# A change to a kernel

A Trainium2 kernel in raw Bass. Each change is traced through the code before it is run; then its result is given, and at the end why.

## The inputs

From the reference program:

~~~python
D_MODEL = 1024
BATCH = 1
SEQ = 256
DEPTH = 1
GRID_W = 64
CTX_LEN = 256
N_MIXERS = 2
MIXER_GDN = 0
MIXER_POOL = 1
N_DIRS = 2
GDN_HEADS = 8
GDN_HEAD_DIM = 128
GDN_KEY_DIM = GDN_HEADS * GDN_HEAD_DIM
GDN_VALUE_DIM = GDN_HEADS * GDN_HEAD_DIM
GDN_QKV_DIM = 2 * GDN_KEY_DIM + GDN_VALUE_DIM
GDN_AB_DIM = N_DIRS * 2 * GDN_HEADS
GDN_PROJ_DIM = GDN_QKV_DIM + GDN_VALUE_DIM + GDN_AB_DIM
CONV_W = 5
CHUNK = 64
POOL_WINDOWS = (2, 4, 8, 16)
POOL_GROUPS = len(POOL_WINDOWS)
POOL_GROUP_DIM = D_MODEL // POOL_GROUPS
N_EXPERTS = 16
EC_CAPACITY_FACTOR = 2
D_EXPERT = 2048
N_MOD = 6
RMS_EPS = 1e-6
DEPTH_2 = 2
Q_BLOCK = 128
D_RNN = 1024
N_RNN_BLOCKS = 8
RNN_BLOCK = D_RNN // N_RNN_BLOCKS
CONV_WIDTH = 4
LRU_C = 8.0
N_HEADS = 16
HEAD_DIM = 64
D_ATTN = N_HEADS * HEAD_DIM
D_FF = 2816
EPS = 1e-6
N_BRANCH = 2
OFF_LRU_X = 0
OFF_LRU_G = OFF_LRU_X + D_RNN
OFF_Q = OFF_LRU_G + D_RNN
OFF_K = OFF_Q + D_ATTN
OFF_V = OFF_K + D_ATTN
OFF_F = OFF_V + D_ATTN
def setup_inputs(seed=0):
    out = dict(first_inputs(seed))
    for name, value in second_inputs(seed + 1).items():
        if name != "x":
            out[name + "_2"] = value
    return out
def setup_inputs(seed=0):
    import zlib
    import numpy as np
    out = dict(_drawn_inputs(seed))
    spreads = {}
    factors = {'ctx': 4.091,
     'c_ctx': 8.0,
     'b_mod': 2.801,
     'norm_mix_g': 8.0,
     'norm_ffn_g': 8.0,
     'gdn_o_gain': 8.0,
     'g_ffn1_2': 4.462,
     'g_mix_2': 4.825,
     'b_gate_2': 8.0,
     'conv_b_2': 2.822,
     'b_a_2': 26.841,
     'b_x_2': 8.0,
     'g_q_2': 8.0,
     'g_k_2': 8.0,
     'g_ffn2_2': 5.088}
    for name, (base, spread) in spreads.items():
        noise = np.random.default_rng([zlib.crc32(name.encode()), seed]).standard_normal(out[name].shape)
        drawn = base * np.exp(spread * noise) if base else spread * noise
        out[name] = __import__('jax').numpy.asarray(drawn.astype(out[name].dtype))
    for name, factor in factors.items():
        out[name] = (out[name] * factor).astype(out[name].dtype)
    return out
~~~

## The kernel

This version passes the check below. Parts that the changes do not touch are left out, as marked.

~~~python
import math
from contextlib import ExitStack
import concourse.bass as bass
from concourse import mybir
ALU = mybir.AluOpType
ACT = mybir.ActivationFunctionType
F32 = mybir.dt.float32
AX_X = mybir.AxisListType.X
P = 128
D = 1024
KC = D // P
T = 256
# ... lines 13 to 15 left out
EXPERTS = 16
# ... lines 17 to 19 left out
NRE = 10
SLAB = 4096
MOD_SLABS = 12
EARLY_MOD = 4
# ... lines 24 to 26 left out
AH = 16
# ... lines 28 to 42 left out
class Signals:
    def __init__(self, nc, ctx, stage, per_turn):
        self.per = per_turn
        self.sem = {n: ctx.enter_context(nc.semaphore(f"{stage}_{n}")) for n in per_turn}
# ... lines 47 to 55 left out
class Turns:
    def __init__(self, nc, ctx, stage, per_turn):
        self.per = per_turn
        self.sem = {n: ctx.enter_context(nc.semaphore(f"{stage}_{n}")) for n in per_turn}
# ... lines 60 to 68 left out
def first_block_mixer(nc, env, ctx, tiles):
    a = env.inputs
    def sb(name, shape):
        return tiles.enter_context(nc.sbuf_tensor(name, shape, F32))
# ... lines 73 to 133 left out
    fs_out = nc.dram_tensor("blocks_out", (4, 2, 64, 1024), F32, kind="Internal").ap()
    s_vec = ctx.enter_context(nc.semaphore("small_loaded"))
    s_x = ctx.enter_context(nc.semaphore("x_loaded"))
    s_ab = ctx.enter_context(nc.semaphore("ab_loaded"))
    s_mod = ctx.enter_context(nc.semaphore("w_mod_late_loaded"))
    s_w = [ctx.enter_context(nc.semaphore(f"w_head_{n}_loaded")) for n in "qkvz"]
    s_wo = [ctx.enter_context(nc.semaphore(f"w_out_{n}_loaded")) for n in range(2)]
    s_fsw = ctx.enter_context(nc.semaphore("blocks_written"))
    s_fsr = ctx.enter_context(nc.semaphore("blocks_read"))
    s_inw = ctx.enter_context(nc.semaphore("inverses_written"))
    s_xl = ctx.enter_context(nc.semaphore("x_blocks_loaded"))
    s_yl = ctx.enter_context(nc.semaphore("y_blocks_loaded"))
    s_h1 = ctx.enter_context(nc.semaphore("y_ps"))
    s_hp = ctx.enter_context(nc.semaphore("y_part_added"))
    rt = Turns(nc, ctx, "router", {"wrp_zero": 1, "c_ps": 1, "c_logits": 1, "mcoef": 1, "wrp": 1})
    early = tiles.enter_context(ExitStack())
# ... lines 150 to 154 left out
    hd = Turns(nc, ctx, "head", {
# ... lines 156 to 159 left out
    pr = Turns(nc, ctx, "pair", {
# ... lines 161 to 165 left out
    env.mix = pr
    env.oT = oT
    env.s_wo = s_wo
    env.s_h1 = s_h1
    env.s_hp = s_hp
    env.mixer_sems = [*rt.sem.values(), *hd.sem.values(), *pr.sem.values(), s_vec, s_x, s_ab, s_mod, *s_w, *s_wo, s_fsw, s_fsr, s_inw, s_xl, s_yl, s_h1, s_hp]
# ... lines 172 to 176 left out
    def blocks_loaded(eng, p, which):
        to, s_in, wide = ((X, s_xl, 2), (Y, s_yl, 4))[which]
        for d in range(2):
            src = fs_out[p, d if which == 0 else 1 - d, 32 * d:32 * d + 32].rearrange("(u b) (i j) -> b i u j", b=4, i=32)
            for b in range(4):
                at = b % wide * 32
                eng.dma_start(to[32 * b:32 * b + 32, 8 * d:8 * d + 8, at:at + 32], src[b]).then_inc(s_in, 16)
    def last_head(p):
        return min(2 * p + 3, HEADS - 1)
    def sync(sp):
        for n in (2, 3, 0, 1):
            src = a["ctx"] if n < 2 else a["x"]
            sp.dma_start(xrow[:, n, :], src[0, (n % 2) * P:(n % 2 + 1) * P, :]).then_inc(s_x, 16)
# ... lines 190 to 193 left out
        for name, n in rows:
            v = a[name]
            v = v if len(v.shape) == 1 else v.rearrange("a b -> (a b)")
# ... lines 197 to 216 left out
        def mod_slab(h):
            if h > 0:
                sp.wait_ge(hd.sem["mod_ps"], hd.at(h - 1, "mod_ps"))
            n = EARLY_MOD + h
            sp.dma_start(ring[:, 4, :].rearrange("p (k n) -> p k n", k=KC), w_mod[:, :, n * 512:(n + 1) * 512]).then_inc(s_mod, 16)
        def blocks_in(p):
            sp.wait_ge(hd.sem["A"], hd.at(2 * p + 1, "A"))
            if p == 1:
                for s in pre.sem.values():
                    sp.sem_clear(s)
# ... lines 227 to 244 left out
        for n in range(EARLY_MOD):
# ... lines 246 to 272 left out
    def tensor(pe):
# ... lines 274 to 279 left out
        def groups(out, n, slot):
            for k in range(KC):
                for q in range(4):
                    i = nc.tensor.matmul(out[32 * q:32 * q + 32, n * P:(n + 1) * P], cact[:, k, :], ring[:, slot, k * 512 + q * P:k * 512 + (q + 1) * P],
# ... lines 284 to 299 left out
        for n in range(EARLY_MOD):
            pe.wait_ge(env.full[n], 16)
            w = ring[:, n, :].rearrange("p (k n q c) -> p k q n c", k=2, n=4, q=4)
            for kk in range(2):
                for q in range(4):
                    i = nc.tensor.matmul(ps[4][32 * q:32 * q + 32, :], cact[:, 2 * n + kk, :], w[:, kk, q], start=(n == 0 and kk == 0), stop=(n == EARLY_MOD - 1 and kk == 1),
# ... lines 306 to 314 left out
        for n in range(EARLY_MOD):
# ... lines 316 to 439 left out
        def levels(p):
# ... lines 441 to 443 left out
            for hh in range(2):
                for t in range(4):
                    at = slice((hh * 4 + t) * 32, (hh * 4 + t + 1) * 32)
                    for n, (d, src, dst) in enumerate(((0, 1, 0), (0, 3, 2), (1, 0, 1), (1, 2, 3))):
                        u = unit(d, hh, t)
                        i = nc.tensor.matmul(ps[0][rows32(dst), at], A[rows32(src), par, u, cols32(dst)], Y[rows32(src), u, cols32(src)],
# ... lines 450 to 458 left out
            for hh in range(2):
                for t in range(4):
# ... lines 461 to 465 left out
                    for d, b, dst in ((0, 0, 1), (1, 3, 2)):
                        u = unit(d, hh, t)
                        i = nc.tensor.matmul(ps[1][rows32(dst), at], G32[rows32(b), hh * 4 + t, :], X[rows32(b), u, cols32(b % 2)],
# ... lines 469 to 475 left out
            for hh in range(2):
                for t in range(4):
                    at = slice((hh * 4 + t) * 64, (hh * 4 + t + 1) * 64)
                    for d, src, dst in ((0, hi, lo), (1, lo, hi)):
                        u = unit(d, hh, t)
                        i = nc.tensor.matmul(ps[0][dst, at], A[src, par, u, dst], Y[src, u, src], start=True, stop=True, skip_group_check=True)
# ... lines 482 to 589 left out
    def scalar(act):
# ... lines 591 to 603 left out
        act.wait_ge(env.slab_free, EARLY_MOD)
# ... lines 605 to 612 left out
        def tap(h, name, dst, bank, j, n):
            got(name + "_ps", h)
            w = 96 + 2 * 24 + j * 8 + h
            nc.scalar.activation(dst, ps[bank][:, 0:n], ACT.Copy, scale=vec[:, w:w + 1]).then_inc(hd.next(name + "tap"), 1)
# ... lines 617 to 953 left out
        unit_cols(0)
        for h in (1, 2, 3):
            head(h)
        for p in range(PAIRS):
            pair(p)
            h = 2 * p + 4
            if h < HEADS:
                head(h)
                head(h + 1)
            elif p == PAIRS - 2:
                for m in range(KC):
                    dve.wait_ge(s_h1, m // 2 * 2 + 2)
                    added(m).then_inc(s_hp, 1)
                nc.vector.scalar_tensor_tensor(env.mcoef[:], modT[:, 0, 32:40], 1.0, vec[:, 72:80], ALU.add, ALU.mult).then_inc(rt.next("mcoef"), 1)
                dve.wait_ge(rt.sem["mcoef"], 1)
                dve.wait_ge(rt.sem["wrp_zero"], 1)
                dve.wait_ge(s_ab, 16 * 5)
                nc.vector.tensor_tensor(env.wrp[:, :, 0:EXPERTS], env.wr, env.mcoef[:].unsqueeze(2).to_broadcast((P, KC, EXPERTS)), ALU.mult).then_inc(rt.next("wrp"), 1)
                dve.wait_ge(rt.sem["c_ps"], 1)
                nc.vector.tensor_copy(env.cvec[:], ps[3][:, 0:EXPERTS]).then_inc(rt.next("c_logits"), 1)
    def gpsimd(pool):
        nc.gpsimd.memset(cact[:], 0.0).then_inc(pre.next("zeroed"), 1)
        pool.wait_ge(env.slab_free, 2)
        nc.gpsimd.memset(env.wrp, 0.0).then_inc(rt.next("wrp_zero"), 1)
        nc.gpsimd.memset(Y, 0.0)
        nc.gpsimd.memset(X, 0.0).then_inc(pre.next("zeroed"), 1)
        pool.wait_ge(env.slab_free, EARLY_MOD)
        for p in range(PAIRS):
            if p:
                pool.wait_ge(s_inw, 32 * p)
            flat = R.rearrange("p i j -> p (i j)")
            nc.gpsimd.memset(flat, 0.0).then_inc(pr.next("r_zero"), 1)
            pool.wait_ge(s_fsr, 32 * (p + 1))
            pool.wait_ge(pr.sem["r_zero"], pr.at(p, "r_zero"))
            nc.gpsimd.tensor_copy(F[32:64], RT[32:64].rearrange("p i j -> p j i")).then_inc(pr.next("f_low"), 1)
            pool.wait_ge(pr.sem["f_low"], pr.at(p, "f_low", 1))
            nc.gpsimd.memset(flat[:, 0:1024:33], 1.0).then_inc(pr.next("fs"), 1)
            for j in range(31):
                m, n = 31 - j, j + 1
                pool.wait_ge(pr.sem["fs"], pr.at(p, "fs", 2 * j + 1))
                t = outer[:, 0:m * n].rearrange("p (m n) -> p m n", m=m)
                nc.gpsimd.tensor_tensor(t, F[:, j + 1:, j:j + 1].to_broadcast((64, m, n)), R[:, j:j + 1, 0:n].to_broadcast((64, m, n)), ALU.mult).then_inc(pr.next("fs"), 1)
                pool.wait_ge(pr.sem["fs"], pr.at(p, "fs", 2 * j + 2))
                i = nc.gpsimd.tensor_tensor(R[:, j + 1:, 0:n], R[:, j + 1:, 0:n], t, ALU.subtract)
                if j < 30:
                    i.then_inc(pr.next("fs"), 1)
                else:
                    i.then_inc(pr.next("f_low"), 1)
            pool.wait_ge(pr.sem["f_low"], pr.at(p, "f_low"))
            nc.gpsimd.tensor_copy(RT, R.rearrange("p i j -> p j i")).then_inc(pr.next("inverses"), 1)
    def close():
        pre.close(1)
        rt.close(1)
        hd.close(HEADS)
        pr.close(PAIRS)
    return (sync, tensor, scalar, vector, gpsimd), close
GATE_UP_DOWN = (("g", 0), ("u", 0), ("g", 1), ("u", 1), ("g", 2), ("u", 2), ("g", 3), ("u", 3),
                ("d", 0), ("d", 1), ("d", 2), ("d", 3))
EXPERT_SLABS = len(GATE_UP_DOWN)
def slabs_through(kind, j):
    return EARLY_MOD + GATE_UP_DOWN.index((kind, j)) + 1
def expert_slab(env, e, i):
# ... lines 1016 to 1021 stand in the diff
def first_block_moe(nc, env, ctx, tiles):
    a = env.inputs
    def sb(name, shape):
        return tiles.enter_context(nc.sbuf_tensor(name, shape, F32))
    const, ring, ps, hT, modT, vec = env.const, env.ring, env.ps, env.hT, env.modT, env.vec
    ident = const[:, C_ID, :]
    ones = const[:, C_ONES, :]
    G = 4
    GC = D // G
    utok = sb("u_token_major", [P, NT, D])
    gain = sb("chosen_gain_shift", [P, 2, 4, 2])
    more = sb("slab_ring_more", [P, NRE - NR, SLAB])
    LAG = 4
    beats = sb("beaten_then_hidden", [P, LAG * (T + P)])
    late = beats[:].rearrange("p (e t) -> p e t", e=LAG)[:, :, 0:T]
    early = beats[:].rearrange("p (e t) -> p e t", e=LAG)[:, :, T:T + P]
    junk = beats[:, 0:512]
    ssq = sb("norm_sums", [P, 2, NT])
    rn = sb("norm_scale", [P, 3, NT])
    lgT = sb("logits_grouped", [P, T])
    lg = sb("logits", [P, NT, EXPERTS])
    aff = sb("affinity", [P, NT, EXPERTS])
    mx = sb("aff_stats", [P, 3, NT])
    cnt = sb("rank_counts", [P, 2, NT, EXPERTS])
    pick = sb("one_hot", [P, NT, EXPERTS, CAP])
    pickg = sb("one_hot_of_group", [P, NT, 4 * CAP])
    gsel = sb("one_hot_gated_rep", [P, NT, G, CAP])
    gpT = lgT
    xg = sb("chosen_xT", [P, 2, KC, 4 * CAP])
    sg = beats[:, 0:512]
    hid = beats[:, 0:512]
    hidT = beats[:, 512:1024].rearrange("p (c s) -> p c s", c=4)
    ys = beats[:, 1024:1024 + GC]
    pre = Signals(nc, ctx, "moe_pre", {n: 0 for n in (
        "h1", "late_ps", "utok_ps", "lgT", "lg_ps", "m_sq", "m_root", "m_self", "m_max", "m_exp", "m_aff", "utok_out",
        "rank_rows_ps", "ranks", "beat_ps", "zeroed", "picked", "xs_ps", "xs_out", "xs_out_a", "m_h2", "rows_zero")})
    ex = Signals(nc, ctx, "expert", {"gsel": EXPERTS, "gpT_ps": EXPERTS, "gpT": EXPERTS, "silu_gate_done": EXPERTS, "hidden": EXPERTS, "hidT_ps": EXPERTS, "hidT": EXPERTS,
                                     "y_out": EXPERTS, "comb_ps": EXPERTS, "pickg": EXPERTS // 4 - 1, "xg_ps": EXPERTS // 2 - 2, "xg": EXPERTS // 2 - 2, "lvecs_ps": 1, "lvecs": 1})
    s_rows = ctx.enter_context(nc.semaphore("layer_rows_loaded"))
    env.m_h2 = pre.sem["m_h2"]
    env.lvecs = ex.sem["lvecs"]
    ROW_BANK = (5, 6, 7, 0, 1, 2, 3, 4)
    def freed(q, i):
        return EARLY_MOD + q * EXPERT_SLABS + i
    def slot_of(s):
        return ring[:, s, :] if s < NR else more[:, s - NR, :]
    def first_bank(k):
        return ps[(6, 7, 0, 1)[k // 2]][:, (k % 2) * P:(k % 2 + 1) * P]
    def late_bank(m):
        return ps[4 + m % 4][:, (m // 4) * T:(m // 4 + 1) * T]
    def layer_rows():
        found = []
        for l in range(LAYERS):
            at = 0
            for name in ("g_ffn1_2", "g_mix_2", "b_gate_2", "conv_w_2", "conv_b_2", "b_a_2", "b_x_2", "lam_2", "g_ffn2_2"):
                v = a[name][l]
                v = v.rearrange("w (n p) -> (w n) p", p=P) if len(v.shape) == 2 else v.rearrange("(n p) -> n p", p=P)
                found.append((env.rows[at:at + v.shape[0], l, :], v))
                at += v.shape[0]
            for name in ("g_q_2", "g_k_2"):
                for half in range(2):
                    found.append((env.rows[at:at + 1, l, half * HD:(half + 1) * HD], a[name][l:l + 1, :]))
                at += 1
            found.append((env.rows[at:at + 1, l, 0:AH], a["b_forget_2"][l:l + 1, :]))
            assert at + 1 == NVL
        assert len(found) == 28
        return found
    def sync(sp):
        rows = layer_rows()
        for e in range(EXPERTS):
            for i in range(NR if e == 0 else 0, EXPERT_SLABS):
                n = e * EXPERT_SLABS + i
# ... lines 1094 to 1100 stand in the diff
                    to, src = rows.pop(0)
                    sp.dma_start(to, src).then_inc(s_rows, 16)
        assert not rows
        for s in env.mixer_sems:
            sp.sem_clear(s)
        env.layer_prefetch(sp)
    def tensor(pe):
        pe.wait_ge(env.mix.sem["oT"], env.mix.at(HEADS // 2 - 1, "oT"))
        def late_token(k):
            pe.wait_ge(pre.sem["h1"], k + 1)
            i = nc.tensor.matmul(ps[0][32 * (k % 4):32 * (k % 4) + 32, 0:T], env.wrp[:, k, :], hT[:, k, :], start=(k < 4), stop=(k >= 4), skip_group_check=True)
            if k == KC - 1:
                i.then_inc(pre.next("late_ps"), 1)
            for t in range(NT):
                i = nc.tensor.transpose(ps[1 + 2 * (k // 4) + t][:, (k % 4) * P:(k % 4 + 1) * P], hT[:, k, t * P:(t + 1) * P], ident)
            if k % 4 == 3:
                i.then_inc(pre.next("utok_ps"), 1)
        for m in range(KC):
            w = ring[:, NR - 1 if m < 4 else 4, :].rearrange("p (k n) -> p k n", k=KC)
            if m >= 4:
                pe.wait_ge(pre.sem["h1"], m - 3)
            for k in (HEADS - 2, HEADS - 1):
                i = nc.tensor.matmul(late_bank(m), w[:, k, (m % 4) * P:(m % 4 + 1) * P], env.oT[:, k, :],
                                     start=(k == HEADS - 2), stop=(k == HEADS - 1), skip_group_check=True)
            i.then_inc(env.s_h1, 1)
            if m >= 2:
                late_token(m - 2)
        late_token(KC - 2)
        late_token(KC - 1)
        pe.wait_ge(pre.sem["lgT"], 1)
        for t in range(NT):
            i = nc.tensor.transpose(ps[0][:, T + t * P:T + (t + 1) * P], lgT[:, t * P:(t + 1) * P], ident)
        i.then_inc(pre.next("lg_ps"), 1)
        for r in range(2):
            for s, src in enumerate((env.mcoef[:], modT[:, 0, 24:32])):
                for h in range(2):
                    i = nc.tensor.matmul(ps[7][64 * h:64 * h + 64, 8 * s + 4 * r:8 * s + 4 * r + 4], const[:, C_ID, r:P:2], src[:, h:KC:2], start=(r == 0 and s == 0), stop=True, skip_group_check=True)
        i.then_inc(pre.next("lg_ps"), 1)
        pe.wait_ge(pre.sem["lgT"], 2)
        pe.wait_ge(pre.sem["m_aff"], 1)
        def rank_rows(e):
            b = ROW_BANK[e // 2]
            if e // 2 >= 4 and e % 2 == 0:
                pe.wait_ge(pre.sem["utok_out"], e // 2 - 3)
            for t in range(NT):
                i = nc.tensor.transpose(ps[b][:, (e % 2) * T + t * P:(e % 2) * T + (t + 1) * P], aff[:, t, e:e + 1].to_broadcast((P, P)), ident)
            if e % 2:
                i.then_inc(pre.next("rank_rows_ps"), 1)
        for e in range(LAG + 2):
            rank_rows(e)
        for e in range(EXPERTS):
            pe.wait_ge(pre.sem["ranks"], 2 * max(e + 1, 2))
            q = e % 4
            one = const[:, C_SLOT, 95 - e // 4:127 - e // 4]
            nc.tensor.matmul(ps[5][32 * q:32 * q + 32, 0:T], one, late[:, e % LAG, :], start=(e < 4), stop=False, skip_group_check=True)
            i = nc.tensor.matmul(ps[5][32 * q:32 * q + 32, 0:P], one, early[:, e % LAG, :], start=False, stop=(e >= EXPERTS - 4), skip_group_check=True)
            i.then_inc(pre.next("beat_ps"), 1)
            if e % 2 and e + LAG + 1 < EXPERTS:
                rank_rows(e + LAG + 1)
                rank_rows(e + LAG + 2)
        pe.wait_ge(pre.sem["lgT"], 3)
        for t in range(NT):
            i = nc.tensor.transpose(ps[5][:, T + t * P:T + (t + 1) * P], lgT[:, t * P:(t + 1) * P], ident)
        i.then_inc(pre.next("lg_ps"), 1)
        def chosen(out, k, onehot):
            for t in range(NT):
                i = nc.tensor.matmul(out, utok[:, t, k // 2 * T + k % 2:(k // 2 + 1) * T:2], onehot[:, t], start=(t == 0), stop=(t == NT - 1), skip_group_check=True)
            return i
        pe.wait_ge(pre.sem["picked"], 2)
        first = pick[:, :, 0:4, :].rearrange("p t e s -> p t (e s)")
        for k in range(KC):
            i = chosen(first_bank(k), k, first)
            if k % 2 == 1:
                i.then_inc(pre.next("xs_ps"), 1)
        pe.wait_ge(pre.sem["zeroed"], 1)
        pe.wait_ge(pre.sem["xs_out"], 2)
        pe.wait_ge(pre.sem["xs_out_a"], 2)
        for m in range(4):
            nc.tensor.matmul(ps[4 + m][:, 0:2], hid[:, 0:P], hid[:, 0:2], start=True, stop=False, skip_group_check=True)
        def column_groups(i, kk, out, x, cols, first, last):
            for c in range(G):
                ins = nc.tensor.matmul(out[32 * c:32 * c + 32, 0:cols], x, slot_of((q * EXPERT_SLABS + i) % NRE).rearrange("p (k n) -> p k n", k=2 if cols == 512 else 4)[:, kk, c * cols:(c + 1) * cols],
                                       start=first, stop=last, skip_group_check=True)
            return ins
        for q in range(EXPERTS):
            x = xg[:, q // 4 % 2, :, q % 4 * CAP:(q % 4 + 1) * CAP]
            if q % 4 in (1, 2) and q + 4 < EXPERTS:
                half = q % 4 - 1
                pe.wait_ge(ex.sem["pickg"], q // 4 + 1)
                for k in range(4 * half, 4 * half + 4):
                    ins = chosen(ps[2][:, (k % 4) * P:(k % 4 + 1) * P], k, pickg)
                ins.then_inc(ex.next("xg_ps"), 1)
            if q == EXPERTS - 1:
                pe.wait_ge(s_rows, 16 * 28)
                for l in range(LAYERS):
                    ins = nc.tensor.transpose(ps[2][:, l * P:l * P + NVL], env.rows[0:NVL, l, :], const[0:NVL, C_ID, 0:NVL])
                ins.then_inc(ex.next("lvecs_ps"), 1)
            for i, (kind, j) in enumerate(GATE_UP_DOWN):
                n = q * EXPERT_SLABS + i
                pe.wait_ge(env.full[n % NRE], 16 * ((n % NRE < EARLY_MOD) + n // NRE + 1))
                if kind == "d":
                    if j == 0:
                        pe.wait_ge(ex.sem["gsel"], q + 1)
                        for t in range(NT):
                            ins = nc.tensor.transpose(ps[3][:, 256 + t * P:256 + (t + 1) * P], gsel[:, t].rearrange("p g s -> p (g s)"), ident)
                        ins.then_inc(ex.next("gpT_ps"), 1)
                        if q == EXPERTS - 1:
                            pe.wait_ge(ex.sem["lvecs"], 1)
                        if q % 4 in (1, 2) and q + 4 < EXPERTS:
                            pe.wait_ge(ex.sem["xg"], q // 4 * 2 + q % 4)
                        pe.wait_ge(ex.sem["hidden"], q + 1)
                        for c in range(4):
                            ins = nc.tensor.transpose(ps[2][:, c * P:(c + 1) * P], hid[:, c:512:4], ident)
# ... lines 1214 to 1219 stand in the diff
                        ins = column_groups(i, kk, ps[0 if kind == "g" else 1], x[:, 2 * j + kk, :], 512, j == 0 and kk == 0, j == 3 and kk == 1)
                ins.then_inc(env.slab_free, 1)
            pe.wait_ge(ex.sem["gpT"], q + 1)
            pe.wait_ge(ex.sem["y_out"], q + 1)
            for half in range(2):
                for g in range(G):
                    ins = nc.tensor.matmul(ps[4 + g][:, half * T:(half + 1) * T], ys[32 * g:32 * g + 32, half * P:(half + 1) * P], gpT[32 * g:32 * g + 32, :],
                                           start=False, stop=False, skip_group_check=True)
            ins.then_inc(ex.next("comb_ps"), 1)
    def scalar(act):
        for half in range(2):
            if half:
                act.wait_ge(pre.sem["late_ps"], 1)
                nc.scalar.activation(lgT[:], ps[0][:, 0:T], ACT.Copy).then_inc(pre.next("lgT"), 1)
            act.wait_ge(pre.sem["utok_ps"], half + 1)
            for t in range(NT):
                if half or t:
                    act.wait_ge(pre.sem["m_sq"], 2 * half + t)
                nc.scalar.activation(junk, ps[1 + 2 * half + t][:, :], ACT.Square, accum_out=ssq[:, half, t:t + 1]).then_inc(pre.next("m_sq"), 1)
        act.wait_ge(pre.sem["lg_ps"], 2)
        i = nc.scalar.activation(gain[:].rearrange("p s j r -> p s r j"), ps[7][:, 0:16].rearrange("p (s r j) -> p s r j", s=2, r=2), ACT.Copy)
        i.then_inc(pre.next("lgT"), 1)
        act.wait_ge(pre.sem["m_self"], 1)
        nc.scalar.activation(rn[:, 1, :], rn[:, 0, :], ACT.Sqrt, scale=1.0 / D, bias=env.eps[:, 0:1]).then_inc(pre.next("m_root"), 1)
        act.wait_ge(pre.sem["m_max"], 1)
        for t in range(NT):
            nc.scalar.activation(aff[:, t, :], lg[:, t, :], ACT.Exp, bias=mx[:, 0, t:t + 1], accum_out=mx[:, 1, t:t + 1]).then_inc(pre.next("m_exp"), 1)
        for n in range(4):
            nc.scalar.activation(utok[:, n % 2, (n // 2) * 512:(n // 2 + 1) * 512], ps[1 + n][:, :], ACT.Copy, scale=rn[:, 2, n % 2:n % 2 + 1]).then_inc(pre.next("utok_out"), 1)
        act.wait_ge(pre.sem["beat_ps"], EXPERTS)
        nc.scalar.activation(lgT[:], ps[5][:, 0:T], ACT.Copy).then_inc(pre.next("lgT"), 1)
        for n in (1, 3):
            act.wait_ge(pre.sem["xs_ps"], n + 1)
            for k in (2 * n, 2 * n + 1):
                i = nc.scalar.activation(xg[:, 0, k, :], first_bank(k), ACT.Identity, scale=gain[:, 0, k // 2, k % 2:k % 2 + 1], bias=gain[:, 1, k // 2, k % 2:k % 2 + 1])
            i.then_inc(pre.next("xs_out_a"), 1)
        for q in range(EXPERTS):
            act.wait_ge(env.slab_free, freed(q, slabs_through("g", 3) - EARLY_MOD))
            nc.scalar.activation(sg, ps[0][:, :], ACT.Silu).then_inc(ex.next("silu_gate_done"), 1)
            act.wait_ge(ex.sem["gpT_ps"], q + 1)
            nc.scalar.activation(gpT[:], ps[3][:, 256:512], ACT.Copy).then_inc(ex.next("gpT"), 1)
            act.wait_ge(ex.sem["hidT_ps"], q + 1)
            nc.scalar.activation(hidT.rearrange("p c s -> p (c s)"), ps[2][:, :], ACT.Copy).then_inc(ex.next("hidT"), 1)
    def vector(dve):
        def link(ins):
            ins.then_inc(pre.next("m_self"), 1)
            dve.wait_ge(pre.sem["m_self"], pre.made["m_self"])
        dve.wait_ge(env.s_hp, KC)
        for m in range(KC):
            dve.wait_ge(env.s_h1, KC + m + 1)
            nc.vector.scalar_tensor_tensor(hT[:, m, :], late_bank(m), modT[:, 0, 16 + m:17 + m], hT[:, m, :], ALU.mult, ALU.add).then_inc(pre.next("h1"), 1)
        dve.wait_ge(pre.sem["lg_ps"], 1)
        dve.wait_ge(pre.sem["m_sq"], 4)
        link(nc.vector.tensor_tensor(rn[:, 0, :], ssq[:, 0, :], ssq[:, 1, :], ALU.add))
        link(nc.vector.reduce_sum(lg[:], ps[0][:, T:2 * T].rearrange("p (t q e) -> p t e q", t=NT, q=4)[:, :, 0:EXPERTS, :], AX_X))
        dve.wait_ge(pre.sem["m_root"], 1)
        link(nc.vector.reciprocal(rn[:, 2, :], rn[:, 1, :]))
        for t in range(NT):
            i = nc.vector.scalar_tensor_tensor(lg[:, t, :], lg[:, t, :], rn[:, 2, t:t + 1], env.cvec[:], ALU.mult, ALU.add)
        link(i)
        link(nc.vector.reduce_max(mx[:, 2, :], lg[:], AX_X))
        nc.vector.tensor_scalar(mx[:, 0, :], mx[:, 2, :], -1.0, None, ALU.mult).then_inc(pre.next("m_max"), 1)
        dve.wait_ge(pre.sem["m_exp"], 2)
# ... lines 1283 to 1314 left out
        for q in range(EXPERTS):
# ... lines 1316 to 1329 left out
            dve.wait_ge(env.slab_free, freed(q, slabs_through("u", 3) - EARLY_MOD))
# ... lines 1331 to 1334 left out
            dve.wait_ge(env.slab_free, freed(q, slabs_through("d", 3) - EARLY_MOD))
# ... lines 1336 to 1344 left out
        env.weighted = weighted
# ... lines 1346 to 1378 left out
SLABS_BEFORE = EARLY_MOD + EXPERTS * EXPERT_SLABS
V_FFN, V_MIX, V_BG, V_CW, V_CB, V_BA, V_BX, V_LAM, V_GQ, V_GK, V_BF, NVL = (0, 96), 8, 16, 32, 64, 72, 80, 88, 104, 105, 106, 107
def layer_slab(env, layer, i):
    name, how, at, n = LAYER_PLAN[i]
    w = env.inputs[name][bass.ds(layer, 1)]
    if how == "blocks":
        return w.rearrange("o n c d -> c (o n) d")
    w = w.rearrange("o (k p) n -> p (o k) n", p=P)
    return w[:, at:at + n, :] if how == "rows" else w[:, :, at:at + n]
FIRST_SLOT = EXPERTS * EXPERT_SLABS % NRE
def layer_slot(i):
    return FIRST_SLOT + i % NRD
def layer_prefetch(nc, env, sp):
    for i in range(NRD):
        sp.wait_ge(env.slab_free, EARLY_MOD + EXPERTS * EXPERT_SLABS - NRE + i + 1)
        env.load(sp, layer_slot(i), layer_slab(env, 0, i))
def second_block(nc, env, out, ctx):
    def sb(name, shape):
        return ctx.enter_context(nc.sbuf_tensor(name, shape, F32))
    const, ring, ps, hT, vec = env.const, env.ring, env.ps, env.hT, env.vec
    ident = const[:, C_ID, :]
    ones = const[:, C_ONES, :]
    vall = env.vall
    lam = sb("lru_softplus", [P, 5, KC])
    uT = sb("layer_uT", [P, KC, T])
    hid = sb("ffn_hidden", [P, FC, T])
    gates = hid[:, 0:16, :]
    Sx = hid[:, 16:22, :].rearrange("p a b -> p (a b)").rearrange("p (b h c) -> p b h c", b=2, h=2)
    qn = sb("qnT", [P, KC, T])
    kn = sb("knT", [P, KC, T])
    vtok = sb("v_tokens", [P, NT, D])
    xr = sb("lru_x", [P, KC, T])
    r = sb("lru_r", [P, KC, T])
    ig = sb("lru_i", [P, KC, T])
    la = xr
    gl = sb("lru_gelu", [P, KC, T])
    ug = gl
    sqn = r
    sqb = r[:].rearrange("p (b n) t -> p b (n t)", n=2)
    oT = qn
    rnb = sb("rnorms", [P, 512])
    rnx = sb("first_rnorm", [P, T])
    pT = (sb("probsT", [P, 384])[:], env.router[:])
    fg = sb("forget", [64 + AH, 3, T])
    cumt = sb("cum_tokens", [P, NT, AH])
    mx = sb("attn_stats", [P, 2, 3, NT, 2])
    xrow = r[:].rearrange("p k t -> p (k t)")
    s_out = env.s_out
    pre = Signals(nc, ctx, "out", {"first_sum_ps": 0, "first_root": 0, "first_self": 0, "first_x": 0, "outT_ps": 0, "out_rows": 0, "out_rows_a": 0})
    ly = Signals(nc, ctx, "layer", {
        "l_self": 86, "lam_x": 1, "ug": 24, "gate_sc": 4, "down_ps": 12, "q_sc": 2, "nsq": 12, "nsum_ps": 3, "nred": 6, "nroot": 3, "xn": 24,
        "up_ps": 212, "gate_act": 40, "hid": 44, "xsums": 72, "wsums": 188, "up_copy": 107, "joined": 116, "res": 12,
        "qk_ps": 4, "qk_sq": 8, "qk_sum_ps": 8, "qk_root": 8, "qk_norm": 8, "v_out": 2,
        "f_in": 1, "f_act": 3, "cum": 1, "cumT_ps": 1, "cumt": 1,
        "xr0": 4, "xr": 4, "ra_ps": 3, "r": 4, "ix_ps": 3, "i": 4, "lgelu": 4, "gate": 8,
        "lam": 1, "ix": 4, "lru_act": 4, "lru": 4,
        "s_ps": 8, "s_masked": 8, "s_max": 8, "s_exp": 8, "p_norm": 8, "pT_ps": 16, "pT": 16, "o_ps": 8, "o_out": 8,
        "yl_ps": 1, "ml": 2, "m": 8})
    spare = [ring[:, slot, :] for slot in (0, 5, 1)]
    assert set((0, 5, 1)).isdisjoint(range(FIRST_SLOT, FIRST_SLOT + NRD))
    wsum = [[spare[par][:, 1024 * i:1024 * (i + 1)].rearrange("p (k n) -> p k n", k=4) for i in range(4)] for par in range(2)]
    wsum_down = [[spare[par][:, 1024 * i:1024 * (i + 1)].rearrange("p (k n) -> p k n", k=2) for i in range(4)] for par in range(2)]
    xsum = [spare[2][:, 512 * i:512 * (i + 1)].rearrange("p (k n) -> p k n", k=4) for i in range(4)]
    hsum = [[spare[2][:, 2048 + 1024 * par + 256 * i:2048 + 1024 * par + 256 * (i + 1)].rearrange("p (k n) -> p k n", k=2) for i in range(4)] for par in range(2)]
    down_kept = [xr[:, 2 * i:2 * i + 2, :].rearrange("p a (b t) -> p (a b) t", b=2) for i in range(4)]
    DOWN_AT = [sum(DOWN[:d]) for d in range(len(DOWN))]
    BANK = {1: 0, 6: 1, 2: 3, 5: 4, 3: 5, 4: 6, 7: 7}
    LAST_ORDER = (1, 6, 7, 2, 5, 3, 4)
    QUARTERS = ((0, 0), (1, 1), (0, 1), (1, 0))
    kept = [[gl[:, 4 * par + i, :].rearrange("p (j t) -> p j t", j=2) for i in range(3)] for par in range(2)]
    UP = 2 * FF // 512
    E_P1, E_P2, E_P6, E_P5, E_P7, E_P3 = range(1, 7)
    J_11, J_22, J_12 = range(1, 4)
    C_P1, C_U2, C_P5 = range(1, 4)
    def quarter(s, i, t):
        c = 4 * s + 2 * i
        return c < FC, hid[:, c % FC:c % FC + 2, t * P:(t + 1) * P]
    def up_at(n, s, event):
        return 151 * n + 1 + 6 * (s - 1) + event
    def joined_at(n, s, event):
        return 86 * n + 3 * (s - 1) + event
    def copied_at(n, s, event):
        return 76 * n + 3 * (s - 1) + event
    def wsum_at(n, s, event):
        return 124 * n + 4 * (s - 1) + event
    def xsum_at(n, event):
        return 44 * n + event
    def hsum_at(n, d, event):
        return 44 * n + 4 + 4 * d + event
    def quarter_of_h(i, t):
        return hT[:, 4 * i:4 * i + 4, t * P:(t + 1) * P]
    def last_hidden(n, d):
        return hid_at(n, 5 + ((DOWN_AT[d] + DOWN[d] - 1) // 2 + 1) // 2)
    def gate_at(n, s):
        return 20 * n + min(2 + 4 * s, 20)
    def hid_at(n, s):
        return 22 * n + (2 if s == 5 else 2 + 4 * (s - 5))
    TAIL = 5
    TAIL_BANKS = ((2, 3, 4), (5, 6, 7), (0, 1, 2), (3, 4, 5), (6, 7, 2))
    TAIL_CHUNK = (4, 0, 4, 0, 4)
    W_P1, W_P5, W_P6, W_P2, W_P7, W_P3 = range(1, 7)
    K_P1, K_P5, K_U2 = range(1, 4)
    J_21 = 4
    tail_x = (gl, oT, oT, xr, xr)
    tail_xsum = [([kn[:].rearrange("p k (h t) -> p (k h) t", h=2)[:, 4 * i:4 * i + 4, :] for i in range(4)], [r[:].rearrange("p k (h t) -> p (k h) t", h=2)[:, 4 * i:4 * i + 4, :] for i in range(4)], xsum)[set_] for set_ in (0, 1, 1, 2, 2)]
    tail_set = (0, 1, 1, 2, 2)
    tail_kept = [[spare[2][:, 2048 + 1024 * par + 256 * i:2048 + 1024 * par + 256 * (i + 1)].rearrange("p (j t) -> p j t", j=2) for i in range(3)] for par in range(2)]
    V_BANKS = ((0, 1, 7), (2, 3, 7))
    def v_up_at(s, event):
        return 61 + 6 * s + event
    def v_joined_at(s, event):
        return 30 + 3 * s + event
    def v_copied_at(s, event):
        return 31 + 3 * s + event
    def v_wsum_at(s, event):
        return 64 + 4 * s + event
    def v_xsum_at(event):
        return 28 + event
    def v_quarter(s, i, t):
        return vtok[:, t, 512 * s + 256 * i:512 * s + 256 * (i + 1)]
    MIX_BANKS = ((0, 1, 2), (3, 1, 2))
    MIX_SLAB = (24, 25, 26, 29, 30, 31, 32, 33)
    def mix_up_at(u, event):
        return 73 + 6 * u + event
    def mix_joined_at(u, event):
        return 36 + 4 * u + event
    def mix_copied_at(u, event):
        return 37 + 3 * u + event
    def mix_wsum_at(u, event):
        return 72 + 4 * u + event
    def mix_quarter(u, i, t):
        tile, first = ((r, 0), (gl, 2), (gates, 4))[u // 2 if u < 4 else 2]
        c = 4 * (u - first) + 2 * i
        return tile[:, c:c + 2, t * P:(t + 1) * P]
# ... lines 1513 to 1522 left out
    def full_at(layer, i):
        s = layer_slot(i)
        return layer * (16 * LAYER_SLABS // NRD) + 16 * (len(range(s, EXPERTS * EXPERT_SLABS, NRE)) + (s < EARLY_MOD) + i // NRD + 1)
# ... lines 1526 to 1536 left out
    def tensor(pe):
        for l in range(LAYERS):
            slab = [0]
            def take():
                i = slab[0]
                pe.wait_ge(env.full[layer_slot(i)], full_at(l, i))
# ... lines 1543 to 1546 left out
            def first_slab(n, name):
# ... lines 1548 to 1550 left out
                for k in range(KC):
                    if k == (4 if l == 0 and n == 0 else 3):
# ... lines 1553 to 1556 left out
                        for kk in range(terms):
                            weight = env.gain0[:, 0, kk:kk + 1].to_broadcast((P, P)) if l == 0 and n == 0 else ones
                            i = nc.tensor.matmul(ps[(3 if l else 7, 3, 7)[n]][:, 0:T], weight, sqn[:, kk, :], start=(kk == 0), stop=(kk == terms - 1))
                        i.then_inc(ly.next("nsum_ps"), 1)
                        if l == 0 and n == 0:
                            for kk in range(KC):
                                i = nc.tensor.matmul(ps[6][:, 0:T], ones, sqn[:, kk, :], start=(kk == 0), stop=(kk == KC - 1))
# ... lines 1564 to 1900 left out
    def bank_of_run(l, name, b, first_slab, before=0):
# ... lines 1902 to 1908 left out
    def scalar(act):
        act.wait_ge(env.lvecs, 1)
        for l in range(LAYERS):
# ... lines 1912 to 1926 left out
            def norm(n):
                for c in range(4):
                    act.wait_ge(ly.sem["res"], ly.value(l, "res", 4 * (n - 1) + c + 1))
                    if n == 2:
                        dst, src = sqn[:, 2 * c:2 * c + 2, :], hT[:, 2 * c:2 * c + 2, :]
                    else:
                        i, t = QUARTERS[c]
                        dst, src = sqn[:, 4 * i:4 * i + 4, t * P:(t + 1) * P], quarter_of_h(i, t)
                    nc.scalar.activation(dst, src, ACT.Square).then_inc(ly.next("nsq"), 1)
                act.wait_ge(ly.sem["nsum_ps"], ly.value(l, "nsum_ps", n + 1))
                nc.scalar.activation(rnb[:, 0:T], ps[(3, 3, 7)[n]][:, 0:T], ACT.Sqrt, bias=env.eps[:, 0:1], scale=1.0 / D).then_inc(ly.next("nroot"), 1)
            def ffn(n):
# ... lines 1939 to 1941 left out
                for s in range(1, UP):
                    X, Y = (two(ps[3 * (s % 2) + i][:, 0:T]) for i in range(2))
                    def copied(event, dst, src):
                        act.wait_ge(ly.sem["up_ps"], ly.value(l, "up_ps", up_at(n, s, event)))
                        nc.scalar.activation(dst, src, ACT.Copy).then_inc(ly.next("up_copy"), 1)
                    def gate_joined(i, t, event):
                        gate, dst = quarter(s, i, t)
                        if gate:
                            act.wait_ge(ly.sem["joined"], ly.value(l, "joined", joined_at(n, s, event)))
                            nc.scalar.activation(dst, dst, ACT.Silu).then_inc(ly.next("gate_act"), 1)
# ... lines 1952 to 1958 left out
                    gate, dst = quarter(s, 1, 0)
                    if gate:
                        act.wait_ge(env.slab_free, through(l, S_UP[n] + s))
                        nc.scalar.activation(dst, X, ACT.Silu).then_inc(ly.next("gate_act"), 1)
# ... lines 1963 to 1988 left out
            def v_copied(s, which):
                dst = tail_kept[s % 2][which]
                made, bank = ((W_P1, 0), (W_P6, 0), (W_P5, 1))[which]
                act.wait_ge(ly.sem["up_ps"], ly.value(l, "up_ps", v_up_at(s, made)))
                nc.scalar.activation(dst.rearrange("p j t -> p (j t)"), ps[V_BANKS[s][bank]][:, 0:T], ACT.Copy).then_inc(ly.next("up_copy"), 1)
# ... lines 1994 to 2002 left out
            for n, (f, s, b) in enumerate(((ACT.Abs, 1.0, 0.0), (ACT.Exp, -1.0, 0.0), (ACT.Ln, 1.0, 1.0))):
                src = fg[0:AH, 0, :] if n == 0 else fg[0:AH, 1, :]
                nc.scalar.activation(fg[0:AH, 1, :], src, f, scale=s, bias=b).then_inc(ly.next("f_act"), 1)
# ... lines 2006 to 2033 left out
            def rx_out(which):
                dst, bias, name, dn, s = ((r, V_BA, "ra_ps", "r", S_WA), (ig, V_BX, "ix_ps", "i", S_WX))[which]
                for b in range(4):
                    act.wait_ge(ly.sem[name], ly.value(l, name, b + 1)) if b < 3 else act.wait_ge(env.slab_free, through(l, s))
                    for j in range(2):
                        n = 2 * b + j
                        i = nc.scalar.activation(dst[:, n, :], ps[(2 + b) % 4][:, j * T:(j + 1) * T], ACT.Sigmoid, bias=vl[:, bias + n:bias + n + 1])
# ... lines 2041 to 2096 left out
            for v in range(TAIL):
                p1, u2, p5 = tail_kept[v % 2]
                X, Y = (two(ps[b][:, 0:T]) for b in TAIL_BANKS[v][0:2])
                for made, dst, src in ((W_P1, p1, X), (W_P5, p5, Y), (W_P6, u2, X)):
                    act.wait_ge(ly.sem["up_ps"], ly.value(l, "up_ps", tail_up_at(v, made)))
                    nc.scalar.activation(dst, src, ACT.Copy).then_inc(ly.next("up_copy"), 1)
# ... lines 2103 to 2107 left out
    def vector(dve):
        for l in range(LAYERS):
# ... lines 2110 to 2170 left out
            def wsums(n, s, first):
# ... lines 2172 to 2181 left out
                if first:
                    dve.wait_ge(env.full[layer_slot(i)], full_at(l, i))
# ... lines 2184 to 2192 left out
            def ffn(n):
# ... lines 2194 to 2196 left out
                for s in range(1, UP):
                    X, Y, Z = (two(ps[3 * (s % 2) + i][:, 0:T]) for i in range(3))
                    p1, u2, p5 = kept[s % 2]
                    def joined(i, t, event, produced, copied, src, own):
                        gate, dst = quarter(s, i, t)
                        dve.wait_ge(ly.sem["up_ps"], ly.value(l, "up_ps", up_at(n, s, produced)))
                        dve.wait_ge(ly.sem["up_copy"], ly.value(l, "up_copy", copied_at(n, s, copied)))
                        nc.vector.tensor_tensor(dst if gate else own, src, own, ALU.add).then_inc(ly.next("joined"), 1)
                        if not gate:
                            dve.wait_ge(ly.sem["gate_act"], ly.value(l, "gate_act", 20 * n + (1 if s == 5 else 20)))
                            dve.wait_ge(ly.sem["joined"], ly.value(l, "joined", joined_at(n, s, event)))
                            nc.vector.tensor_tensor(dst, own, dst, ALU.mult).then_inc(ly.next("hid"), 1)
# ... lines 2209 to 2215 left out
                    gate, dst = quarter(s, 1, 0)
                    if not gate:
                        dve.wait_ge(env.slab_free, through(l, S_UP[n] + s))
                        nc.vector.tensor_tensor(dst, X, dst, ALU.mult).then_inc(ly.next("hid"), 1)
# ... lines 2220 to 2232 left out
                def half_added(i, t, src):
                    return nc.vector.scalar_tensor_tensor(quarter_of_h(i, t), src, 0.5, quarter_of_h(i, t), ALU.mult, ALU.add)
# ... lines 2235 to 2291 left out
            def v_wsums(s, first):
# ... lines 2293 to 2296 left out
                if first:
                    dve.wait_ge(env.full[layer_slot(i)], full_at(l, i))
# ... lines 2299 to 2312 left out
            for b in range(8):
                dve.wait_ge(ly.sem["qk_root"], ly.value(l, "qk_root", b + 1))
                link(nc.vector.reciprocal(rnb[:], rnb[:]))
                dst, g = (qn, V_GQ) if b < 4 else (kn, V_GK)
                raw = qn[:, 2 * b:2 * b + 2, :] if b < 2 else two(ps[b % 4][:, :])
                nc.vector.scalar_tensor_tensor(dst[:, 2 * (b % 4):2 * (b % 4) + 2, :], raw, vl[:, g:g + 1], two(rnb[:]), ALU.mult, ALU.mult).then_inc(ly.next("qk_norm"), 1)
# ... lines 2319 to 2333 left out
            def mix_wsums(u, first):
# ... lines 2335 to 2338 left out
                if first:
                    dve.wait_ge(env.full[layer_slot(i)], full_at(l, i))
# ... lines 2341 to 2348 left out
            def mix_joined(u, i, t, made, copied, bank, own):
                src = two(ps[MIX_BANKS[u % 2][bank]][:, 0:T])
                if own is None:
                    dve.wait_ge(env.slab_free, through(l, MIX_SLAB[u]))
                    ins = nc.vector.tensor_copy(mix_quarter(u, i, t), src)
                else:
                    dve.wait_ge(ly.sem["up_ps"], ly.value(l, "up_ps", mix_up_at(u, made)))
                    dve.wait_ge(ly.sem["up_copy"], ly.value(l, "up_copy", mix_copied_at(u, copied)))
                    ins = nc.vector.tensor_tensor(mix_quarter(u, i, t), src, tail_kept[u % 2][own], ALU.add)
# ... lines 2358 to 2442 left out
            def tail_wsums(v, first):
# ... lines 2444 to 2447 left out
                if first:
                    dve.wait_ge(env.full[layer_slot(i)], full_at(l, i))
# ... lines 2450 to 2460 left out
            def tail_joined(v, i, t, event, made, copied, src, own):
                c = TAIL_CHUNK[v] + 2 * i
                cols = slice(t * P, (t + 1) * P)
                if own is not None:
                    dve.wait_ge(ly.sem["up_ps"], ly.value(l, "up_ps", tail_up_at(v, made)))
                    dve.wait_ge(ly.sem["up_copy"], ly.value(l, "up_copy", tail_copied_at(v, copied)))
                    nc.vector.tensor_tensor(own, src, own, ALU.add).then_inc(ly.next("joined"), 1)
                    dve.wait_ge(ly.sem["joined"], ly.value(l, "joined", tail_joined_at(v, event)))
                else:
                    dve.wait_ge(env.slab_free, through(l, S_LO + 1 + v))
                    own = src
# ... lines 2472 to 2541 left out
def build(nc, inputs, out):
    env = Env()
    env.inputs = inputs
    with ExitStack() as ctx:
        env.ctx = ctx
        def sb(name, shape):
            return ctx.enter_context(nc.sbuf_tensor(name, shape, F32))
        env.const = sb("const_masks", [P, N_SHARED, P])
        env.ring = sb("slab_ring", [P, NR, SLAB])
        env.hT = sb("hT", [P, KC, T])
        env.modT = sb("modT", [P, 2, 48])
        env.vec = sb("vec_cols", [P, 216])
        env.eps = sb("eps_col", [P, 2])
        env.router = sb("router_then_probs", [P, 384])
        env.wr = env.router[:, 0:KC * EXPERTS].rearrange("p (k e) -> p k e", k=KC)
        env.wrp = env.router[:, KC * EXPERTS:].rearrange("p (k e) -> p k e", k=KC)
        env.mcoef = sb("moe_coef", [P, KC])
        env.cvec = sb("shift_logits", [P, EXPERTS])
        env.rows = sb("layer_vec_rows", [P, LAYERS, P])
        env.vall = sb("layer_vecs_all", [P, LAYERS, NVL])
        env.gain0 = sb("first_gains", [P, 2, KC])
        env.ps = [ctx.enter_context(nc.psum_tensor(f"bank{i}", [P, 512], F32)) for i in range(8)]
        env.full = [ctx.enter_context(nc.semaphore(f"slot_full{i}")) for i in range(NRE)]
        env.s_out = ctx.enter_context(nc.semaphore("out_stored"))
        env.slab_free = env.ctx.enter_context(nc.semaphore("slab_free"))
        def load(eng, slot, src):
            k, n = src.shape[1], src.shape[2]
            eng.dma_start(env.ring[:, slot, 0:k * n].rearrange("p (k n) -> p k n", k=k), src).then_inc(env.full[slot], 16)
        env.load = load
        env.moe_prefetch = lambda sp, first, end: moe_prefetch(nc, env, sp, first, end)
        env.layer_prefetch = lambda sp: layer_prefetch(nc, env, sp)
        with ExitStack() as mixer_ctx, ExitStack() as tiles:
            mixer, mixer_close = first_block_mixer(nc, env, mixer_ctx, tiles)
            tiles.close()
            moe, moe_close = first_block_moe(nc, env, ctx, tiles)
        dense, dense_close = second_block(nc, env, out, ctx)
# ... lines 2578 to 2629 left out
_INS = ["x", "c", "ctx", "c_ctx", "w_mod", "b_mod", "norm_mix_g", "norm_ffn_g", "gdn_w_in", "gdn_conv_w", "gdn_a_log",
# ... lines 2631 to 2634 left out
def kernel(**inputs):
# ... lines 2636 to 2641 left out
    for name in _INS:
        arrays[f"in_{name}"] = _np.ascontiguousarray(inputs[name])
        aps[name] = nc.dram_tensor(f"in_{name}", arrays[f"in_{name}"].shape, _mybir.dt.float32, kind="ExternalInput").ap()
    arrays["in_masks"] = constants()
    aps["const"] = nc.dram_tensor("in_masks", arrays["in_masks"].shape, _mybir.dt.float32, kind="ExternalInput").ap()
# ... lines 2647 to 2650 left out
~~~

## The check

Each version is built for the chip and then run in the instruction-level simulator with its race detector on. The run must end, and the outputs must be finite and agree with the reference within bounds. A version can fail by a data race, a semaphore race, a deadlock, NaN or inf, wrong values, a read of memory that it has not written, or a refusal by the build. The simulator fills memory that was never written with NaN and refuses most reads of bytes that still belong to an earlier tile.

## Change 1, to the kernel above

~~~diff
--- before.py
+++ after.py
@@ -1016,6 +1016,10 @@
     kind, j = GATE_UP_DOWN[i]
     w = env.inputs[{"g": "moe_w_gate", "u": "moe_w_up", "d": "moe_w_down"}[kind]][0]
     return w[bass.ds(e, 1)].rearrange("o (j p r) n -> p (o j) r n", p=P, r=4 if kind == "d" else 2)[:, j]
+def last_slab_signal(env, r):
+    n = EXPERTS * EXPERT_SLABS - 1
+    slot = (n - r * 2) % NRE
+    return env.full[slot], 16 * ((slot < EARLY_MOD) + len(range(slot, n, NRE)) + 1)
 def moe_prefetch(nc, env, sp, first, end):
     for i in range(first, end):
         env.load(sp, i, expert_slab(env, 0, i))
@@ -1094,7 +1098,12 @@
                 if n >= NRE:
                     sp.wait_ge(env.slab_free, freed(0, n - NRE + 1))
                 src = expert_slab(env, e, i)
-                sp.dma_start(slot_of(n % NRE).rearrange("p (k n) -> p k n", k=src.shape[1]), src).then_inc(env.full[n % NRE], 16)
+                dst = slot_of(n % NRE).rearrange("p (k n) -> p k n", k=src.shape[1])
+                if n == EXPERTS * EXPERT_SLABS - 1:
+                    for r in range(4):
+                        sp.dma_start(dst[:, r:r + 1], src[:, r:r + 1]).then_inc(last_slab_signal(env, r)[0], 16)
+                else:
+                    sp.dma_start(dst, src).then_inc(env.full[n % NRE], 16)
                 if e == 1 and i == 0:
                     sp.wait_ge(pre.sem["rows_zero"], 1)
                 if 1 <= e <= 3 and rows:
@@ -1214,6 +1223,8 @@
                         ins.then_inc(ex.next("hidT_ps"), 1)
                         pe.wait_ge(ex.sem["hidT"], q + 1)
                     for kk in range(4):
+                        if n == EXPERTS * EXPERT_SLABS - 1 and kk:
+                            pe.wait_ge(*last_slab_signal(env, kk))
                         ins = column_groups(i, kk, ps[3], hidT[:, kk, 32 * j:32 * j + 32], GC, j == 0 and kk == 0, j == 3 and kk == 3)
                 else:
                     for kk in range(2):
~~~

### Trace

1. Hunks in order.
 - Hunk 1 adds `last_slab_signal(env, r)`, which maps r to a semaphore `env.full[slot]` and a threshold.
 - Hunk 2 (sync) splits the load of slab n = 191 (e = 15, i = 11, kind "d", j = 3) into four DMAs, one per `dst[:, r:r + 1]`. Each increments its own `full` semaphore by 16.
 - Hunk 3 (tensor) adds a wait on `last_slab_signal(env, kk)` before the matmuls of kk = 1, 2, 3 of that slab.

2. Values of the helper. EXPERTS * EXPERT_SLABS = 16 * 12 = 192, so n = 191, and NRE = 10.
 - r = 0: slot 191 % 10 = 1, below EARLY_MOD = 4. range(1, 191, 10) is 1, 11, ..., 181, 19 members. Threshold 16 * (1 + 19 + 1) = 336.
 - r = 1: slot 189 % 10 = 9. range(9, 191, 10) is 9, ..., 189, 19 members. Threshold 16 * 20 = 320.
 - r = 2: slot 7, members 7, ..., 187, again 19 and 320.
 - r = 3: slot 5, members 5, ..., 185, again 19 and 320.

3. Do the totals reach those thresholds? Slot 9 takes 19 ordinary loads, 304, and the piece makes 320. Slots 7 and 5 are alike. Slot 1 takes one early mod load, 19 ordinary loads through n = 181, and piece 0: 336. The generic wait for n = 191 is `16 * ((1 < 4) + 191 // 10 + 1)` = 16 * 21 = 336, so it asks for piece 0 alone. No threshold is out of reach, so no hang arises here.

4. Shapes and bytes. For "d" the source is `p (o j) r n` with r = 4, `[:, j]`, giving [128, 4, 1024]. `dst` is slot 1 viewed as [128, 4, 1024]. Each piece is [128, 1, 1024], 4 KiB per partition, with equal shapes on both sides. `column_groups` for cols = GC = 256 views the slot with k = 4 and reads `[:, kk, c * 256:(c + 1) * 256]`, precisely piece kk. The data dependency piece by piece is therefore kk = 0 on full[1] and kk = 1, 2, 3 on full[9], full[7], full[5]. The reads match the pieces they wait for.

5. Overwrite of slot 1. The four DMAs follow `sp.wait_ge(env.slab_free, freed(0, n - NRE + 1))` = 4 + 182 = 186, which says that slabs 0 to 181 are consumed. Slab 181 was the previous occupant of slot 1, so the write is ordered behind its last matmul.

6. Could a later user see a shifted count? `layer_slot` starts at FIRST_SLOT = 192 % 10 = 2, and the assert keeps slots 0, 5 and 1 outside the range of NRD slots. With 5 excluded and a start of 2, the range ends at 4 at most. `full_at` thus concerns only slots 2 to 4; the additions on 5, 7 and 9 do not touch it. Slot 1 still gains exactly 16 before its wait. Second-block writes to spare slots 1 and 5 depend on lines partly left out, but the increment of `slab_free` for slab 191 follows all of its matmuls, each behind its piece's wait, as before.

7. Now the other waits on full[9], full[7] and full[5]. The tensor queue waits, for slab 189, on `env.full[9]` at 16 * (18 + 1) = 304. For slab 187 it waits on full[7] at 304, and for slab 185 on full[5] at 304. Before the change, could two loads on one semaphore be in flight together? Load n + 10 is issued only after slab n is freed, so the wait for n had already passed. One load at a time was in flight per semaphore.

8. The same question for the new pieces. Load 189 is issued once slab 179 is freed (`slab_free` >= 184), load 190 once 180 is freed, and the pieces of 191 once 181 is freed (>= 186). At that moment the tensor queue may be only at slab 182. Nothing waits for full[9] to reach 304 before sync issues piece 1 with its +16 on full[9]. Load 189 moves 2 MiB and may still be running. full[9] is then 288 plus partial increments of load 189 plus partial increments of piece 1, both from unfinished transfers.

9. Does the sync queue order them? The Trainium skill (DMA: Bandwidth & Descriptors) says that completion is not FIFO per issuing engine. It also says that when two in-flight DMAs share one semaphore, early engine completions of the later one can fill the count of the earlier. Both here span 128 partitions, so up to 16 engines post +1 each. Engine 0 may finish its shares of 189 and of piece 1 while engine 15 still writes 189. The wait for 304 can then pass with part of slab 189 stale in slot 9. So the wait at 304 can be met by different increments.

10. Slots 7 and 5. Load 187 is issued after slab 177 is freed, load 185 after 175. The tensor queue's waits for 185 and 187 also come after slab 181, so they too are unordered with pieces 3 and 2. Load 185 is the oldest, but no wait on sync establishes that it is complete. Three semaphores share the fault. Piece 0 on full[1] is clean: wait 320 for slab 181 passed before `slab_free` 186.

11. Is the final threshold 320 sound? By kk = 1 of slab 191 the queue has passed the 304 waits, and 320 needs every increment of both DMAs, so that wait is exact. The fault lies only in the earlier 304 waits.

12. Weighing. Deadlock is ruled out by the totals, bounds and shapes hold, and the arithmetic of the result is unchanged. The unordered +16 on full[5], full[7] and full[9] against pending waits for 304 is present in the program's ordering, whatever the timing. A stale read of slab 185, 187 or 189 would be its consequence, as a data race. The semaphore itself is met first, so a semaphore race is the forecast. The remaining doubt is whether the detector treats DMAs of one queue as ordered.

Verdict before the run: it fails with a semaphore race (chance of passing: 20 in 100).

### Result

The version failed with a semaphore race.

~~~text
SemaphoreRace: PE (I-5833) waits for semaphore $105 slot_full5 >= 304, which can be met by SP (I-684) (incremented it to 304) and also by SP (I-699) (incremented it to 320): on hardware the wait may pass after either.
~~~

## Trying a fix

Steps 8 and 10 found this fault. `slot_full5` at 304 is the PE wait for slab 185; SP's I-684 is that slab's load, reaching 304. SP's I-699 is piece r = 3, reaching 320. Pieces r = 1 and 2 repeat it on full[9] and full[7].

~~~diff
--- before.py
+++ after.py
@@ -1102,5 +1102,7 @@
                 if n == EXPERTS * EXPERT_SLABS - 1:
                     for r in range(4):
-                        sp.dma_start(dst[:, r:r + 1], src[:, r:r + 1]).then_inc(last_slab_signal(env, r)[0], 16)
+                        piece_full, piece_count = last_slab_signal(env, r)
+                        sp.wait_ge(piece_full, piece_count - 16)
+                        sp.dma_start(dst[:, r:r + 1], src[:, r:r + 1]).then_inc(piece_full, 16)
                 else:
                     sp.dma_start(dst, src).then_inc(env.full[n % NRE], 16)
~~~

SP now waits for 304 on full[9], full[7] and full[5] before each added increment, which is thus ordered after every increment that the PE waits count. The wait for 320 on full[1] is already met. Loads 189, 187 and 185 were issued earlier and finish without later SP work, so no deadlock follows. Totals, bytes and SBUF space stay unchanged. The remaining risk is a second fault in left-out users of these semaphores. Chance of passing: 91 in 100.

The patched version passed the check.

The pass confirms that a wait by sync before each piece removes the reported race, with no deadlock. It cures the fault: each borrowed increment now follows the increments that the 304 waits count. Given up is the overlap of pieces 1 to 3 with load 189, since pieces 2 and 3 queue behind that wait, as does `env.layer_prefetch(sp)`. Separate semaphores would be another place. The patched version was not run on a chip.

## Why change 1 failed

The rule comes from the message: a wait for at least a count is unsafe when it "can be met by" an increment that it did not count. Such an increment is safe when it is ordered after the wait, or after the increments that the wait counted.

The Trainium skill (DMA: Bandwidth & Descriptors) gives the chip side in step 9: the queue could read stale bytes of slab 185 (not run). In the passing kernel `freed(0, n - NRE + 1)` kept one load per semaphore in flight.

The trace in hindsight. Step 8 decided it: sync may issue the pieces while the tensor queue is only at slab 182, so the 304 waits may still be pending. Step 9 gave the rule of completion order. Steps 3, 8, 9 and 10 hold.

The message names only `slot_full5`; the fault on slots 7 and 9 remains arithmetic, and the patched version guards all three. The result settles the doubt of step 12: the checker does not treat DMAs of one queue as completing in order. Step 6 touched left-out lines on the spare slots and settled nothing from them; the pass of the patched version, with the same totals on slots 5, 7 and 9, shows no fault there.

To carry over. When a split load borrows a slot's `full` semaphore for an extra piece, check that every earlier wait on that semaphore has passed, or that the increments it counts have all arrived, before the piece is issued. A reachable and exact final threshold says nothing about the waits still pending below it.
